# Hybrid transformer block: attention, mLSTM mixer, product-key expert layer

A Trainium2 kernel in Tile, and a series of changes to it. Each change is traced through the code, then its result is given.

The kernel streams weight slabs of 128 × 1024 through `strm`, splits each into a high and a low part and accumulates the products in PSUM, one `step` per unit of `run`. Work that belongs between the matmuls waits in three lists: `later` for deferred evacuations, `side` for costed entries paced by `pace[0]`, and `rows_todo` for the row work of the first 32 tokens. Those 32 tokens gather expert rows into six `slab` buffers, while the other 224 tokens use a dense grid `W` of 128 expert blocks in which each element becomes gate times Gelu. `W[0]` is `wA` with 80 blocks and `W[1]` holds the remaining 48, opened only after the top-k pool `tk` is closed. The order of the Python calls fixes the data dependencies, and the framework adds the semaphore waits for them.

## The inputs

The reference program's inputs, by name, type and shape:

~~~text
x: float32 [1, 256, 2048]
norm_mix_g: float32 [1, 2048]
w_in: float32 [1, 2048, 9736]
b_in: float32 [1, 9736]
conv_w: float32 [1, 4, 2048]
conv_b: float32 [1, 2048]
q_norm_g: float32 [1, 64]
k_norm_g: float32 [1, 64]
sinks: float32 [1, 16]
ml_norm_g: float32 [1, 1024]
w_proj_att: float32 [1, 1024, 2048]
w_proj_ml: float32 [1, 1024, 2048]
w_out: float32 [1, 2048, 2048]
norm_ffn_g: float32 [1, 2048]
w_peer_q: float32 [1, 2048, 2048]
peer_keys: float32 [1, 8, 2, 128, 128]
peer_u: float32 [1, 16384, 2048]
peer_v: float32 [1, 16384, 2048]
~~~

## The kernel

This version passes the check below. Parts that the changes do not touch are left out, as marked.

~~~python
from contextlib import ExitStack
import concourse.bass as bass
import concourse.tile as tile
from concourse import mybir
from concourse._compat import with_exitstack
from concourse.masks import make_identity
F32 = mybir.dt.float32
F32R = mybir.dt.float32r
U32 = mybir.dt.uint32
I32 = mybir.dt.int32
AF = mybir.ActivationFunctionType
OP = mybir.AluOpType
AX = mybir.AxisListType
PSUM = bass.MemoryType.PSUM
DRAM = bass.MemoryType.DRAM
P = 128
T = 256
NT = T // P
D = 2048
KT = D // P
AH, AKV, DH = 16, 4, 64
MH, MD = 4, 256
PH, NK, TOPK = 8, 128, 16
NE = NK
EPS = 1e-6
NEG = -1e30
LOW = -3.0e38
HU = 1024
QU = 512
SP = 32
ND = T - SP
PARTS = P // SP
HD = D // PARTS
ROW = 0.75
@with_exitstack
def hybrid_block_kernel(ctx: ExitStack, tc: tile.TileContext, a, out):
    nc = tc.nc
    V, S, G, PE = nc.vector, nc.scalar, nc.gpsimd, nc.tensor
    cst = ctx.enter_context(tc.tile_pool(name="cst", bufs=1))
    strm = ctx.enter_context(tc.tile_pool(name="strm", bufs=4))
    xx = ctx.enter_context(tc.tile_pool(name="xx", bufs=1))
    dram = ctx.enter_context(tc.tile_pool(name="dram", bufs=1, space=DRAM))
    pmm = ctx.enter_context(tc.tile_pool(name="pmm", bufs=4, space=PSUM))
    psd = ctx.enter_context(tc.tile_pool(name="psd", bufs=4, space=PSUM))
    def pool(stack, name, bufs=1):
        return stack.enter_context(tc.tile_pool(name=name, bufs=bufs, reuse_waits="tile"))
    S.preload_act_table_set("natural_log_exp_and_others")
    ident = cst.tile([P, P], F32, name="ident")
    make_identity(nc, ident)
    ones = cst.tile([P, P], F32, name="ones")
    V.memset(ones, 1.0)
    rb = cst.tile([P, T], F32, name="rb")
    rcol = cst.tile([P, NT], F32, name="rcol")
    gcol = cst.tile([P, 2 * KT], F32, name="gcol")
    nc.sync.dma_start(gcol, a["gcol"])
    def rows(src, n):
        return bass.AP(tensor=src.tensor, offset=src.offset, ap=[[0, P], [1, n]])
    def rsqrt_(dst, src, tmp, n):
        V.tensor_scalar(src, src, 1.0 / n, EPS, op0=OP.mult, op1=OP.add)
        S.activation(dst, src, AF.Ln)
        S.activation(dst, dst, AF.Exp, scale=-0.5)
        V.tensor_mul(tmp, dst, dst)
        V.tensor_mul(tmp, tmp, src)
        V.tensor_scalar(tmp, tmp, -0.5, 1.5, op0=OP.mult, op1=OP.add)
        V.tensor_mul(dst, dst, tmp)
    def sigm(dst, src, nbias=0.0):
        S.activation(dst, src, AF.Exp, scale=-1.0, bias=nbias)
        V.tensor_scalar(dst, dst, 1.0, 1e38, op0=OP.add, op1=OP.min)
        sh = list(dst.shape)
        r = wk.tile(sh, F32, name=f"sr{sh[1]}", bufs=2)
        S.activation(r, dst, AF.Ln)
        S.activation(r, r, AF.Exp, scale=-1.0)
        V.tensor_mul(dst, dst, r)
        V.scalar_tensor_tensor(dst, dst, 2.0, r, op0=OP.subtract, op1=OP.mult, reverse0=True)
    def split(hi, lo, src):
        S.activation(hi, src, AF.Copy)
        V.tensor_sub(lo, src, hi.bitcast(F32))
    def load(src):
        raw = strm.tile([P, HU], F32, name="raw")
        nc.sync.dma_start(raw, src)
        return raw
    def parts_of(raw):
        hi = strm.tile([P, HU], F32R, name="hi", bufs=2)
        lo = strm.tile([P, HU], F32R, name="lo", bufs=2)
        split(hi, lo, raw)
        return hi, lo
# ... lines 87 to 89 left out
    def cost(x):
        return x[0] if isinstance(x, tuple) else 1.0
    def tick():
        x = side.pop(0)
        f = x[1] if isinstance(x, tuple) else x
        if callable(f):
            f()
        elif next(f, f) is None:
            side.insert(min(1, len(side)), x)
    def flush():
        while later:
            later.pop(0)()
    def drain():
        flush()
        while side:
            tick()
    def step(parts, consume, rate):
# ... lines 107 to 118 left out
        while side and pace[0] >= cost(side[0]):
            pace[0] -= cost(side[0])
            tick()
    def run(units, rate=1.0):
        ready = None
        for u in units:
            nxt = (parts_of(load(u[0])), u[1])
            if ready:
                step(*ready, rate)
            ready = nxt
        if ready:
            step(*ready, rate)
    def ws_units(src, X, evac, kts=KT):
        st = {}
        per = HU // P
        def consume(h):
            def f(parts):
                if h == 0:
                    st["ps"] = pmm.tile([P, QU], F32, name="mm")
                ps = st["ps"]
                hi, lo = parts
                for j in range(per):
                    k = h * per + j
                    w = slice(j * P, (j + 1) * P)
                    PE.matmul(ps, hi[:, w], X[:, k].rearrange("p s t -> p (s t)"), start=(k == 0), stop=False)
                for j in range(per):
                    k = h * per + j
                    w = slice(j * P, (j + 1) * P)
                    PE.matmul(ps[:, :T], lo[:, w], X[:, k, 0], start=False, stop=(k == kts - 1))
                if h == kts // per - 1:
                    evac(ps)
            return f
        return [(src[:, h * HU:(h + 1) * HU], consume(h)) for h in range(kts // per)]
    def wm_units(src, X, evac, pre):
# ... lines 153 to 155 left out
        def consume(h):
            def f(parts):
                if h == 0:
                    st["ps"] = [pmm.tile([P, QU], F32, name="mm") for _ in range(NT)]
                    pre()
                hi, lo = [[part[:, q * QU:(q + 1) * QU] for q in range(per)] for part in parts]
                todo = [(q, t) for q in range(per) for t in range(NT)]
                for q, t in todo:
                    k = h * per + q
                    ts = slice(t * P, (t + 1) * P)
                    PE.matmul(st["ps"][t], xh[:, k, ts], hi[q], start=(k == 0), stop=False)
                    PE.matmul(st["ps"][t], xl[:, k, ts], hi[q], start=False, stop=False)
                for q, t in todo:
                    k = h * per + q
                    ts = slice(t * P, (t + 1) * P)
                    PE.matmul(st["ps"][t], xh[:, k, ts], lo[q], start=False, stop=(k == KT - 1))
                if h == KT // per - 1:
                    for t in range(NT):
                        evac(t, st["ps"][t])
            return f
        return [(src[:, h * HU:(h + 1) * HU], consume(h)) for h in range(KT // per)]
    def total(dst, a_, b_):
        S.activation(dst, b_, AF.Copy)
        V.tensor_add(dst, a_, dst)
    def finish_norm(acc):
        ps = psd.tile([P, QU], F32, name="sd")
        PE.matmul(ps[:, :T], ones, acc, start=True, stop=True)
        nv = wk.tile([P, T], F32, name="nv", tag="b1", bufs=NB["b1"])
        nsc = wk.tile([P, T], F32, name="nsc", tag="b1", bufs=NB["b1"])
        S.activation(nv, ps[:, :T], AF.Copy)
        rsqrt_(rb, nv, nsc, D)
        pc = psd.tile([P, QU], F32, name="sd")
# ... lines 188 to 190 left out
    x1d = dram.tile([T, D], F32, name="x1d")
    xgd = dram.tile([P, KT, ND], F32, name="xgd")
    exd = dram.tile([SP, PH * TOPK], F32, name="exd")
    X = xx.tile([P, KT, 2, T], F32R, name="X")
    mixer = ExitStack()
    mg = pool(mixer, "mg", 1)
    acol = mg.tile([P, 2 * KT * 6 + 2 * KT], F32, name="acol")
# ... lines 198 to 203 left out
    at = mg.tile([P, KT // 2, 2, T], F32R, name="at")
    mlx = mg.tile([P, KT // 2, 2, T], F32R, name="mlx")
    sqa = mg.tile([P, T], F32, name="sqa")
    wk = pool(mixer, "wk", 2)
    NB = {"b4": 4, "b2": 3, "b1": 6}
    mixs = ExitStack()
    mix = pool(mixs, "mix", 1)
    nbg = mg.tile([P, 2 * KT], F32, name="nbg")
    def load_x(c):
        xt = wk.tile([P, 4, T], F32, name="xt", tag="b4", bufs=NB["b4"])
        nc.sync.dma_start(xt, a["xT"][:, c * 4:(c + 1) * 4])
        return xt
    def norm_x(c):
        xt = xts[c]
        for j in range(4):
            k = c * 4 + j
            sq = wk.tile([P, T], F32, name="sq", tag="b1", bufs=NB["b1"])
# ... lines 221 to 228 left out
            xg = wk.tile([P, T], F32, name="xg", tag="b1", bufs=NB["b1"])
            V.tensor_scalar(xg, xt[:, j], gcol[:, k:k + 1], None, op0=OP.mult)
            split(X[:, k, 0], X[:, k, 1], xg)
    bgt = mix.tile([2 * MH, 1], F32, name="bgt")
    diff = mix.tile([P, P], F32, name="diff")
    tri = mix.tile([P, P], F32, name="tri")
    mskT = mix.tile([P, P], F32, name="mskT")
    msk = mix.tile([P, 2, P], F32, name="msk")
    sel = mix.tile([MH, MH, P], F32, name="sel")
    snk = mix.tile([P, AH], F32, name="snk")
# ... lines 239 to 247 left out
    gt = mix.tile([P, NT, 2 * MH], F32, name="gt")
    cc = mix.tile([P, 3, MH], F32, name="cc")
    em = mix.tile([P, NT, MH], F32, name="em")
    mr = [mix.tile([MH, 3, P], F32, name=f"mr{i}") for i in range(2)]
    mrow = mr[1]
    def evac_if(ps):
        rows_ = mix.tile([2 * MH, T], F32, name="ifr")
# ... lines 255 to 258 left out
        def turn_gates():
            gps = psd.tile([P, QU], F32, name="sd")
            for t in range(NT):
                PE.transpose(gps[:, t * 8:t * 8 + 8], rows_[:, t * P:(t + 1) * P], ident[:2 * MH, :2 * MH])
            V.tensor_copy(gt, gps[:, 0:16].rearrange("p (t g) -> p t g", g=8))
            side.append(gate_chain())
        later.append(turn_gates)
    def gate_chain():
        fg = gt[:, :, 4:8]
        ig = gt[:, :, 0:4]
        lf = mix.tile([P, NT, MH], F32, name="lf")
        lft = mix.tile([P, NT, MH], F32, name="lft")
# ... lines 271 to 277 left out
        bps = psd.tile([P, QU], F32, name="sd")
# ... lines 279 to 281 left out
        bt = mix.tile([P, NT, MH], F32, name="bt")
# ... lines 283 to 286 left out
        cps = psd.tile([P, QU], F32, name="sd")
# ... lines 288 to 291 left out
        r0 = mix.tile([MH, 1], F32, name="r0")
# ... lines 293 to 304 left out
        mps = psd.tile([P, QU], F32, name="sd")
# ... lines 306 to 310 left out
    zqk = mix.tile([P, KT, T + 3], F32, name="zqk")
    G.memset(zqk[:, :, 0:3], 0.0)
    mqk = zqk[:, :, 3:]
    def conv(n):
        z = zqk[:, n]
        ac = wk.tile([P, T], F32, name="ac", tag="b1", bufs=NB["b1"])
        S.activation(ac, z[:, 0:T], AF.Identity, bias=cb[:, n:n + 1], scale=cw[:, n, 0:1])
        for j in range(1, 4):
            V.scalar_tensor_tensor(ac, z[:, j:j + T], cw[:, n, j:j + 1], ac, op0=OP.mult, op1=OP.add)
        e = wk.tile([P, T], F32, name="e", tag="b1", bufs=NB["b1"])
        sigm(e, ac)
        V.tensor_mul(mqk[:, n], ac, e)
    def evac_conv(n):
        def f(ps):
            total(mqk[:, n], ps[:, :T], ps[:, T:])
            V.tensor_mul(mqk[:, n], mqk[:, n], rb)
            later.append(lambda: S.activation(mqk[:, n], mqk[:, n], AF.Identity, bias=bz[:, n:n + 1]))
            side.append(lambda: conv(n))
        return f
# ... lines 330 to 358 left out
    aqk = mix.tile([P, NT, 1280], F32, name="aqk", tag="aqk")
    av = mix.tile([P, NT, 256], F32, name="av")
    v1 = mix.tile([P, NT, MH, MD + 1], F32, name="v1")
    V.memset(v1[:, :, :, MD:MD + 1], 1.0)
    bt_cur = {}
    def pre_bias(b):
        def f():
            t = wk.tile([P, QU], F32, name="bb")
            nc.sync.dma_start(t, rows(a["bm"][b:b + 1], QU))
            bt_cur[b] = t
        return f
# ... lines 370 to 372 left out
            def stt(dst, sl):
                V.scalar_tensor_tensor(dst, ps[:, sl] if len(dst.shape) == 2 else
                                       ps[:, sl].rearrange("p (h d) -> p h d", d=MD),
                                       rcol[:, t:t + 1],
                                       bb[:, sl] if len(dst.shape) == 2 else
                                       bb[:, sl].rearrange("p (h d) -> p h d", d=MD),
                                       op0=OP.mult, op1=OP.add)
# ... lines 380 to 393 left out
    NQ = AH + AKV
    ss = mix.tile([P, NT, NQ], F32, name="ss")
    sst = mix.tile([P, NT, NQ], F32, name="sst")
    rq = mix.tile([P, NT, NQ], F32, name="rq")
    for t in range(NT):
        for g in range(5):
            sqt = wk.tile([P, 4, DH], F32, name="sq", tag="b1", bufs=NB["b1"])
            src = aqk[:, t, g * 256:(g + 1) * 256].rearrange("p (h d) -> p h d", d=DH)
            S.activation(sqt, src, AF.Square)
            V.tensor_reduce(ss[:, t, g * 4:(g + 1) * 4], sqt, axis=AX.X, op=OP.add)
    rsqrt_(rq, ss, sst, DH)
    qkT = mg.tile([P, AH // 2 + AKV, T], F32, name="qkT", tag="gA")
    qT = qkT[:, 0:AH // 2]
    kT = qkT[:, AH // 2:]
    for t in range(NT):
        ts = slice(t * P, (t + 1) * P)
        for g in range(4):
            src = aqk[:, t, g * 256:(g + 1) * 256].rearrange("p (h d) -> p h d", d=DH)
            V.tensor_mul(src, src, rq[:, t, g * 4:(g + 1) * 4].unsqueeze(2).to_broadcast([P, 4, DH]))
            ps = psd.tile([P, QU], F32, name="sd")
            for j in range(2):
                PE.transpose(ps[:, j * P:(j + 1) * P], aqk[:, t, g * 256 + j * P:g * 256 + (j + 1) * P], ident)
            S.activation(qT[:, 2 * g:2 * g + 2, ts], ps[:, 0:T].rearrange("p (j q) -> p j q", q=P),
                         AF.Copy, scale=qg)
        kd = wk.tile([P, AKV, 2, DH], F32, name="kd", tag="b2", bufs=NB["b2"])
        ksrc = aqk[:, t, 1024:1280].rearrange("p (h d) -> p h d", d=DH)
        for j in range(2):
            V.tensor_mul(kd[:, :, j], ksrc, rq[:, t, AH:NQ].unsqueeze(2).to_broadcast([P, AKV, DH]))
        ps = psd.tile([P, QU], F32, name="sd")
        for j in range(AKV):
            PE.transpose(ps[:, j * P:(j + 1) * P], kd[:, j].rearrange("p a d -> p (a d)"), ident)
        S.activation(kT[:, :, ts], ps.rearrange("p (j q) -> p j q", q=P), AF.Copy, scale=kg)
    def attend(t, g):
        ts = slice(t * P, (t + 1) * P)
        k0 = 0 if t else P
        nk = T - k0
        s2 = wk.tile([P, 4, T], F32, name="s2", tag="b4", bufs=NB["b4"])
        for hp in range(2):
            ps = psd.tile([P, QU], F32, name="sd")
# ... lines 433 to 438 left out
            V.scalar_tensor_tensor(
                s2[:, hp::2, k0:], ps.rearrange("p (j k) -> p j k", k=T)[:, :, k0:],
                DH ** -0.5,
                msk.rearrange("p b k -> p (b k)")[:, k0:].unsqueeze(1).to_broadcast([P, 2, nk]),
                op0=OP.mult, op1=OP.add)
        yield
        mx = wk.tile([P, 3, 4], F32, name="mx")
        V.tensor_reduce(mx[:, 0], s2[:, :, k0:], axis=AX.X, op=OP.max)
        V.tensor_max(mx[:, 0], mx[:, 0], snk[:, g * 4:(g + 1) * 4])
        V.tensor_sub(mx[:, 1], snk[:, g * 4:(g + 1) * 4], mx[:, 0])
        V.tensor_scalar(mx[:, 0], mx[:, 0], -1.0, None, op0=OP.mult)
        S.activation(mx[:, 1], mx[:, 1], AF.Exp)
        for h in range(4):
            S.activation(s2[:, h, k0:], s2[:, h, k0:], AF.Exp, bias=mx[:, 0, h:h + 1],
                         accum_out=mx[:, 2, h:h + 1])
        V.tensor_add(mx[:, 2], mx[:, 2], mx[:, 1])
# ... lines 455 to 457 left out
        po = psd.tile([P, QU], F32, name="sd")
        blocks = range(k0 // P, NT)
        for kb in blocks:
            pt = psd.tile([P, QU], F32, name="sd")
# ... lines 462 to 464 left out
            pT = wk.tile([P, 4, P], F32, name="pT", tag="b2", bufs=NB["b2"])
            S.activation(pT, pt.rearrange("p (h q) -> p h q", q=P), AF.Copy)
            yield
            tv = kb if t else 0
# ... lines 469 to 474 left out
        split(at[:, 2 * g:2 * g + 2, 0, ts], at[:, 2 * g:2 * g + 2, 1, ts], pov)
    side += [attend(t, g) for t in range(NT) for g in range(AKV)]
    mo = mix.tile([P, NT, MH * MD], F32, name="mo", tag="aqk")
    units = []
    for b in range(3, 7):
        units += wm_units(a["w_tok"][b], X, evac_wm(b), pre_bias(b))
    run(units, 1.75)
    drain()
    mlg = mix.tile([P, MH * MD], F32, name="mlg")
    nc.sync.dma_start(mlg, rows(a["mlg"], MH * MD))
# ... lines 485 to 489 left out
    def mlstm_head(h):
        pm = psd.tile([P, QU], F32, name="sd")
        PE.matmul(pm[:, 0:T], sel[:, h], mrow[:, 0:NT].rearrange("h t q -> h (t q)"), start=True, stop=True)
        yield
        dT = wk.tile([P, 3, P], F32, name="dT")
        for j, t in ((0, 0), (1, 1)):
            V.scalar_tensor_tensor(dT[:, j], pm[:, t * P:(t + 1) * P], -1.0, mskT, op0=OP.mult, op1=OP.add)
            S.activation(dT[:, j], dT[:, j], AF.Exp, bias=cc[:, j, h:h + 1])
        S.activation(dT[:, 2], pm[:, P:T], AF.Exp, bias=cc[:, 2, h:h + 1], scale=-1.0)
        yield
        ps = psd.tile([P, QU], F32, name="sd")
# ... lines 501 to 507 left out
        yield
        sc = MD ** -0.5
        V.scalar_tensor_tensor(dT[:, 0], ps[:, 0:P], sc, dT[:, 0], op0=OP.mult, op1=OP.mult)
        V.scalar_tensor_tensor(dT[:, 2], ps[:, P:T], sc, dT[:, 2], op0=OP.mult, op1=OP.mult)
        V.scalar_tensor_tensor(dT[:, 1], ps[:, T:T + P], sc, dT[:, 1], op0=OP.mult, op1=OP.mult)
        hv = wk.tile([P, NT, MD], F32, name="hv", tag="b2", bufs=NB["b2"])
        sm = wk.tile([P, 4, NT], F32, name="sm")
        yield
        for t in range(NT):
            pn = psd.tile([P, QU], F32, name="sd")
# ... lines 518 to 525 left out
            V.tensor_copy(sm[:, 1, t:t + 1], pn[:, MD:MD + 1])
            V.tensor_scalar(den, sm[:, 1, t:t + 1], -1.0, None, op0=OP.mult)
            V.tensor_max(den, den, sm[:, 1, t:t + 1])
            V.tensor_max(den, den, em[:, t, h:h + 1])
            V.reciprocal(den, den)
            V.tensor_scalar(hv[:, t], pn[:, 0:MD], den, None, op0=OP.mult)
            sq = wk.tile([P, T], F32, name="sq", tag="b1", bufs=NB["b1"])
            S.activation(sq, hv[:, t], AF.Square, accum_out=sm[:, 2, t:t + 1])
        rsqrt_(sm[:, 0], sm[:, 2], sm[:, 1], MD)
        for t in range(NT):
            V.scalar_tensor_tensor(hv[:, t], hv[:, t], sm[:, 0, t:t + 1], mo[:, t, h * MD:(h + 1) * MD],
                                   op0=OP.mult, op1=OP.mult)
        yield
        pt = psd.tile([P, QU], F32, name="sd")
# ... lines 540 to 544 left out
        split(mlx[:, 2 * h:2 * h + 2, 0], mlx[:, 2 * h:2 * h + 2, 1], ptv)
    side += [mlstm_head(h) for h in range(MH)]
    gA = mg.tile([P, KT, T], F32, name="gA", tag="gA")
    def sig(dst, ps, n):
        total(dst, ps[:, :T], ps[:, T:])
        V.tensor_mul(dst, dst, rb)
        later.append(lambda: sigm(dst, dst, nbg[:, n:n + 1]))
    def evac_gA(n):
        return lambda ps: sig(gA[:, n], ps, n)
    gm = {}
    def evac_gM(n):
        def f(ps):
            gm[n] = wk.tile([P, T], F32, name="gm", tag="b1", bufs=NB["b1"])
            sig(gm[n], ps, KT + n)
        return f
    def evac_pA(n):
        def f(ps):
            s = wk.tile([P, T], F32, name="pa", tag="b1", bufs=NB["b1"])
            total(s, ps[:, :T], ps[:, T:])
            V.tensor_mul(gA[:, n], s, gA[:, n])
        return f
    def evac_pM(n):
        def f(ps):
            s = wk.tile([P, T], F32, name="pm", tag="b1", bufs=NB["b1"])
            total(s, ps[:, :T], ps[:, T:])
            V.tensor_mul(gm[n], s, gm[n])
            V.tensor_add(gm[n], gm[n], gA[:, n])
            split(mx_[:, n, 0], mx_[:, n, 1], gm[n])
        return f
# ... lines 574 to 576 left out
    for n in range(KT):
        units += ws_units(a["w_pa"][n], at, evac_pA(n), kts=KT // 2)
    run(units, 1.0)
    drain()
    mixs.close()
    late = pool(mixer, "late", 1)
    mx_ = late.tile([P, KT, 2, T], F32R, name="mx_")
    units = []
    for n in range(KT + 1):
# ... lines 586 to 590 left out
        units += ws_units(a["w_pm"][n], mlx, evac_pM(n), kts=KT // 2)
    run(units)
    X2 = xx.tile([P, KT, 2, T], F32R, name="X")
    stage = {}
    def turn_x1(n, x1, so):
        pt = psd.tile([P, QU], F32, name="sd")
# ... lines 597 to 603 left out
    def evac_out(n):
        def f(ps):
            if n % 4 == 0:
                stage["x"] = wk.tile([P, 4, T], F32, name="xt", tag="b4", bufs=NB["b4"])
                nc.sync.dma_start(stage["x"], a["xT"][:, n:n + 4])
                stage["o"] = wk.tile([P, NT, QU], F32, name="xo", tag="b4", bufs=NB["b4"])
# ... lines 610 to 612 left out
            sq = wk.tile([P, T], F32, name="sq", tag="b1", bufs=NB["b1"])
            S.activation(sq, x1, AF.Square)
            if n == 0:
                G.tensor_copy(sqa, sq)
            else:
                G.tensor_add(sqa, sqa, sq)
            xg = wk.tile([P, T], F32, name="xg", tag="b1", bufs=NB["b1"])
            V.tensor_scalar(xg, x1, gcol[:, KT + n:KT + n + 1], None, op0=OP.mult)
            split(X2[:, n, 0], X2[:, n, 1], xg)
            S.dma_start(xgd[:, n], xg[:, SP:])
            later.append(lambda so=stage["o"]: turn_x1(n, x1, so))
        return f
    units = []
    for n in range(KT):
        units += ws_units(a["w_o"][n], mx_, evac_out(n))
    run(units)
    flush()
    finish_norm(sqa)
    mixer.close()
    exc = pool(ctx, "exc", 1)
    NS = PH * TOPK
    iot = ones
    G.iota(iot, pattern=[[1, P]], base=0, channel_multiplier=0, allow_small_or_imprecise_dtypes=True)
    gT = exc.tile([P, T], F32, name="gT")
    i0T = exc.tile([P, T], F32, name="i0T")
    i1T = exc.tile([P, T], F32, name="i1T")
    part = exc.tile([P, 1], F32, name="part")
    for c in range(PARTS):
        V.memset(part[c * SP:(c + 1) * SP], float(c))
    pair = exc.tile([P, SP], F32, name="pair")
    V.tensor_reduce(pair, ident.rearrange("p (c t) -> p t c", c=PARTS), axis=AX.X, op=OP.add)
    NSL = 6
    slab = [exc.tile([P, HD], F32, name=f"slab{j}") for j in range(NSL)]
    NA = 80
    wA = exc.tile([P, NA, ND], F32, name="wA")
    eb = pool(ctx, "eb", 2)
    def load_xg():
        nc.sync.dma_start(wA[:, 0:KT], xgd)
    def norm_xg(c):
        xs = wA[:, 4 * c:4 * c + 4]
        V.tensor_mul(xs, xs, rb[:, SP:].unsqueeze(1).to_broadcast([P, 4, ND]))
    load_xg()
    second = []
    tks = ExitStack()
    tk = pool(tks, "tk", 1)
    keysT = tk.tile([P, 2 * PH, NK], F32, name="keysT", tag="keysT")
    nc.sync.dma_start(keysT, a["keysT"])
    sc = tk.tile([P, NT, 2 * PH, NK], F32, name="sc")
    st_ = tk.tile([P, NT, 2 * PH, TOPK], F32, name="st_")
    it_ = tk.tile([P, NT, 2 * PH, TOPK], U32, name="it_")
    itf = tk.tile([P, NT, 2 * PH, TOPK], F32, name="itf")
    def top16(vals, ov, oi):
        V.max(out=ov[:, 0:8], in_=vals)
        V.max_index(oi[:, 0:8], ov[:, 0:8], vals)
        V.match_replace(vals, ov[:, 0:8], vals, LOW)
        V.max(out=ov[:, 8:16], in_=vals)
        V.max_index(oi[:, 8:16], ov[:, 8:16], vals)
    def score(n, q):
        p2 = psd.tile([P, QU], F32, name="sd")
        for t in range(NT):
            PE.matmul(p2[:, t * NK:(t + 1) * NK], q[:, t * P:(t + 1) * P], keysT[:, n], start=True, stop=True)
        def take():
            S.activation(sc[:, :, n], p2[:, 0:NT * NK].rearrange("p (t k) -> p t k", k=NK), AF.Copy)
            later.append(rank)
        def rank():
            for t in range(NT):
                (side, second)[t].append((1.7, lambda t=t: top16(sc[:, t, n], st_[:, t, n], it_[:, t, n])))
        later.append(take)
    def evac_q(n):
        def g(ps):
            q = eb.tile([P, T], F32, name="z")
            total(q, ps[:, :T], ps[:, T:])
            V.tensor_mul(q, q, rb)
            later.append(lambda: score(n, q))
        return lambda ps: later.append(lambda: g(ps))
    W = [wA, None]
    def wv(i):
        return W[0][:, i] if i < NA else W[1][:, i - NA]
    done = {"tok": 0, "e": 0}
    def sum_u(i, ps):
        z = eb.tile([P, ND], F32, name="z")
        total(z, ps[:, :ND], ps[:, ND:2 * ND])
        later.append(lambda: act_u(i, z))
    def act_u(i, z):
        k = done["tok"]
        if k < ND:
            S.activation(wv(i)[:, k:], z[:, k:], AF.Gelu)
        if k > 0:
            S.activation(z[:, :k], z[:, :k], AF.Gelu)
            V.tensor_mul(wv(i)[:, :k], wv(i)[:, :k], z[:, :k])
        done["e"] = i + 1
    own = {}
    def u_units(i0, i1):
        st = {}
        per = HU // P
        def consume(i, h):
            def f(parts):
                Xn = own["Xn"]
                if h == 0:
                    st["ps"] = pmm.tile([P, QU], F32, name="mm")
                ps = st["ps"]
                hi, lo = parts
                for j in range(per):
                    k = h * per + j
                    w = slice(j * P, (j + 1) * P)
                    PE.matmul(ps[:, :2 * ND], hi[:, w], Xn[:, k].rearrange("p s t -> p (s t)"),
                              start=(k == 0), stop=False)
                for j in range(per):
                    k = h * per + j
                    w = slice(j * P, (j + 1) * P)
                    PE.matmul(ps[:, :ND], lo[:, w], Xn[:, k, 0], start=False, stop=(k == KT - 1))
                if h == KT // per - 1:
                    later.append(lambda: sum_u(i, ps))
            return f
        return [(a["u"][i][:, h * HU:(h + 1) * HU], consume(i, h)) for i in range(i0, i1) for h in range(KT // per)]
    E0 = 58
    a16 = tk.tile([P, TOPK], F32, name="a16")
    G.iota(a16, pattern=[[1, TOPK]], base=0, channel_multiplier=0, allow_small_or_imprecise_dtypes=True)
    ts_ = tk.tile([P, PH, TOPK], F32, name="ts_")
    po_ = tk.tile([P, PH, TOPK], U32, name="po_")
    ab = tk.tile([P, 2, PH, TOPK], U32, name="ab")
    abf = tk.tile([P, 2, PH, TOPK], F32, name="abf")
    pf = tk.tile([P, PH, TOPK], F32, name="pf")
    iv = tk.tile([P, 3, NS], F32, name="iv")
    gs = tk.tile([P, 2, PH], F32, name="gs")
    NC = 4 * TOPK + 12 * 4
    def pick16(t, h):
        cd = tk.tile([P, NC], F32, name="cd", bufs=2)
        s0, s1 = st_[:, t, 2 * h], st_[:, t, 2 * h + 1]
        for o, a0, a1, nb in ((0, 0, 4, TOPK), (4 * TOPK, 4, TOPK, 4)):
            n = a1 - a0
            V.tensor_tensor(cd[:, o:o + n * nb].rearrange("p (a b) -> p a b", b=nb),
                            s0[:, a0:a1].unsqueeze(2).to_broadcast([P, n, nb]),
                            s1[:, 0:nb].unsqueeze(1).to_broadcast([P, n, nb]), op=OP.add)
        top16(cd, ts_[:, h], po_[:, h])
    def decode(t):
        V.tensor_copy(itf[:, t], it_[:, t])
        V.tensor_scalar(ab[:, 0], po_, 4, None, op0=OP.logical_shift_right)
        V.tensor_scalar(ab[:, 1], po_, 2, None, op0=OP.logical_shift_right)
        V.tensor_copy(abf, ab)
        V.tensor_copy(pf, po_)
        fa, fb = abf[:, 0], abf[:, 1]
        V.scalar_tensor_tensor(fa, fb, -12.0, fa, op0=OP.add, op1=OP.max)
        V.scalar_tensor_tensor(fb, fa, -16.0, pf, op0=OP.mult, op1=OP.add)
        V.scalar_tensor_tensor(pf, fa, -4.0, pf, op0=OP.mult, op1=OP.add)
        V.scalar_tensor_tensor(fb, pf, -48.0, fb, op0=OP.add, op1=OP.max)
    HG = PH // 2
    def lookup(t, c, g):
        hs = slice(g * HG, (g + 1) * HG)
        sh = [P, HG, TOPK, TOPK]
        oh = own["oh"][:, g]
        V.tensor_tensor(oh, abf[:, c, hs].unsqueeze(3).to_broadcast(sh),
                        a16.unsqueeze(1).unsqueeze(1).to_broadcast(sh), op=OP.is_equal)
        src = itf[:, t].rearrange("p (h c) k -> p c h k", c=2)[:, c, hs]
        G.tensor_mul(oh, oh, src.unsqueeze(2).to_broadcast(sh))
        yield
        V.tensor_reduce(iv[:, c, g * HG * TOPK:(g + 1) * HG * TOPK], oh, axis=AX.X, op=OP.add)
    def gates(t):
        gv = iv[:, 2].rearrange("p (h k) -> p h k", k=TOPK)
        V.tensor_sub(gv, ts_, ts_[:, :, 0:1].to_broadcast([P, PH, TOPK]))
        S.activation(gv, gv, AF.Exp)
        V.tensor_reduce(gs[:, 0], gv, axis=AX.X, op=OP.add)
        V.reciprocal(gs[:, 1], gs[:, 0])
        V.tensor_mul(gv, gv, gs[:, 1].unsqueeze(2).to_broadcast([P, PH, TOPK]))
    def turn(t):
        later.append(lambda: turn_pe(t))
    def turn_pe(t):
        pi = psd.tile([P, QU], F32, name="sd")
        for c in range(3):
            PE.transpose(pi[:, c * P:(c + 1) * P], iv[:, c], ident)
        V.tensor_copy(i0T[:, t * P:(t + 1) * P], pi[:, 0:P])
        V.tensor_copy(i1T[:, t * P:(t + 1) * P], pi[:, P:2 * P])
        V.tensor_copy(gT[:, t * P:(t + 1) * P], pi[:, 2 * P:3 * P])
    tables = {"u": a["ur"], "v": a["v"].rearrange("e (c d) -> (e c) d", d=HD)}
    def turn_to_grid():
        own["Xn"] = xx.tile([P, KT, 2, ND], F32R, name="X")
        for c in range(KT // 4):
            k = slice(4 * c, 4 * c + 4)
            split(own["Xn"][:, k, 0], own["Xn"][:, k, 1], wA[:, k])
    own["x"] = exc.tile([P, HD], F32, name="ox")
    own["ixf"] = slab[NSL - 2][:, 0:NS]
    own["dots"] = exc.tile([P, NS], F32, name="odots")
    own["ix"] = exc.tile([P, NS], U32, name="oix")
    own["zt"] = exc.tile([P, SP], F32, name="ozt")
    def fetch(table, s):
        ix = own["ix"]
        G.indirect_dma_start(out=slab[s % NSL], out_offset=None, in_=tables[table],
                             in_offset=bass.IndirectOffsetOnAxis(ap=ix[:, s:s + 1], axis=0))
    def quarter_rows(dst, src):
        for c in range(PARTS):
            G.dma_start(dst[c * SP:(c + 1) * SP], src[:, c * HD:(c + 1) * HD])
    def own_x():
        quarter_rows(own["x"], x1d[0:SP])
        g = a["grow"]
        quarter_rows(slab[NSL - 1], bass.AP(tensor=g.tensor, offset=g.offset, ap=[[0, SP], [1, D]]))
    def own_index():
        V.tensor_mul(own["x"], own["x"], slab[NSL - 1])
        ef = tk.tile([SP, NS], F32, name="ef")
        V.scalar_tensor_tensor(ef, iv[0:SP, 0], float(NK), iv[0:SP, 1], op0=OP.mult, op1=OP.add)
        G.dma_start(exd, ef)
        for c in range(PARTS):
            G.dma_start(own["ixf"][c * SP:(c + 1) * SP], exd)
    def own_rows():
        V.tensor_scalar(own["ixf"], own["ixf"], float(PARTS), part, op0=OP.mult, op1=OP.add)
        V.tensor_copy(own["ix"], own["ixf"])
        for s in range(NSL):
            fetch("u", s)
        rows_todo.extend([lambda s=s: dot(s) for s in range(NS)])
    def dot(s):
        sl = slab[s % NSL]
        (V.scalar_tensor_tensor(sl, sl, 1.0, own["x"], op0=OP.mult, op1=OP.mult,
                                    accum_out=own["dots"][:, s:s + 1]))
        if s + NSL < NS:
            fetch("u", s + NSL)
    def own_weights():
        zt, wt, wgt = own["zt"], slab[0][:, 0:NS], own["dots"]
        zp = psd.tile([P, QU], F32, name="sd")
        PE.matmul(zp[:, 0:SP], own["dots"], pair, start=True, stop=True)
        yield
        V.tensor_mul(zt, zp[:, 0:SP], rb[:, 0:SP])
        S.activation(zt, zt, AF.Gelu)
        V.tensor_mul(wt.rearrange("p (c t) -> p c t", c=PARTS), zt.unsqueeze(1).to_broadcast([P, PARTS, SP]),
                     gT[:, 0:SP].unsqueeze(1).to_broadcast([P, PARTS, SP]))
        yield
        wp = psd.tile([P, QU], F32, name="sd")
        PE.transpose(wp[:, 0:NS], wt, ident)
        V.tensor_copy(wgt, wp[:, 0:NS])
        for s in range(NSL):
            fetch("v", s)
    def add_row(s):
        w = own["dots"][:, s:s + 1]
        if s == 0:
            (V.tensor_scalar(own["x"], slab[0], w, None, op0=OP.mult))
        else:
            (V.scalar_tensor_tensor(own["x"], slab[s % NSL], w, own["x"], op0=OP.mult, op1=OP.add))
        if s + NSL < NS:
            fetch("v", s + NSL)
    def choose():
        own["oh"] = tk.tile([P, 2, HG, TOPK, TOPK], F32, name="oh", tag="keysT")
        for t in range(NT):
            if t:
                side.extend(second)
            side.extend([(1.9, lambda t=t, h=h: pick16(t, h)) for h in range(PH)])
            side.extend([(2.6, lambda t=t: decode(t)), (0.9, lambda t=t: gates(t))])
            side.extend([(1.2, lookup(t, c, g)) for c in range(2) for g in range(2)])
            side.append((1.3, lambda t=t: turn(t)))
            if t == 0:
                side.extend([(1.0, own_index)] + [(1.0, lambda: None)] * 4 + [(0.5, own_rows)])
        own_x()
    def first(f, u):
        def g(parts):
            f()
            u[1](parts)
        return (u[0], g)
    row_rate[0] = 0.5
    in_order = tc.manual_schedule()
    in_order.__enter__()
    units = []
    for n in range(2 * PH):
        units += ws_units(a["w_pq"][n], X2, evac_q(n))
    ue = u_units(0, E0)
    ue[0] = first(turn_to_grid, ue[0])
    ue[4] = first(choose, ue[4])
    for c in range(KT // 4):
        units[20 + 2 * c] = first(lambda c=c: norm_xg(c), units[20 + 2 * c])
    run(units + ue, 1.1)
    drain()
    tks.close()
    wpool = pool(ctx, "wpool", 1)
    W[1] = wpool.tile([P, NE - NA, ND], F32, name="wB")
    TG = 4
    def scatter(t0):
        A = eb.tile([P, TG, NK], F32, name="A")
        B = eb.tile([P, TG, NK], F32, name="B")
        V.tensor_tensor(A, iot.unsqueeze(1).to_broadcast([P, TG, NK]),
                        i0T[:, t0:t0 + TG].unsqueeze(2).to_broadcast([P, TG, NK]), op=OP.is_equal)
        for j in range(TG):
            t = t0 + j
            G.tensor_scalar(B[:, j], iot, i1T[:, t:t + 1], gT[:, t:t + 1], op0=OP.is_equal, op1=OP.mult)
        yield
        ps = psd.tile([P, TG, NK], F32, name="sd")
        for j in range(TG):
            PE.matmul(ps[:, j], B[:, j], A[:, j], start=True, stop=True)
        yield
        m = done["e"]
        c0 = t0 - SP
        for s, (lo, hi) in enumerate(((0, NA), (NA, NE))):
            for x0, x1, mul in ((lo, min(max(m, lo), hi), True), (max(min(m, hi), lo), hi, False)):
                if x1 <= x0:
                    continue
                dst = W[s][:, x0 - lo:x1 - lo, c0:c0 + TG]
                src = ps[:, :, x0:x1].rearrange("p t i -> p i t")
                if mul:
                    V.tensor_mul(dst, src, dst)
                else:
                    S.activation(dst, src, AF.Copy)
        done["tok"] = c0 + TG
    side += [(0.7, scatter(t0)) for t0 in range(SP, T, TG)]
    left = 2 * (NE - E0) - 6
    row_rate[0] = len(rows_todo) / left
    row_rate[0] = len(rows_todo) / (left - 4)
    rate2 = (ROW * len(rows_todo) + 2.1 * len(side)) / left
    units2 = u_units(E0, NE)
    NB2 = HU // P
    NR = 8
    EG = 4
    ring = xx.tile([P, NR, 2, ND], F32R, name="X")
# ... lines 920 to 923 left out
    oT = [eb.tile([P, 2, ND], F32, name="oT", tag="AB"[j % 2]) for j in range(NB2 // 2)]
# ... lines 925 to 927 left out
    def load_x1():
        nc.sync.dma_start(x1[0:n0, 0], x1d[SP:P])
        nc.sync.dma_start(x1[:, 1], x1d[P:T])
        for c in range(PARTS):
            nc.sync.dma_start(x1s[c * SP:(c + 1) * SP], x1d[0:SP, c * HD:(c + 1) * HD])
    acc = {}
    def split_w(i):
        e = slice(i % NR, i % NR + EG)
        src = W[0][:, i:i + EG] if i < NA else W[1][:, i - NA:i - NA + EG]
        split(ring[:, e, 0], ring[:, e, 1], src)
    def v_consume(i, h):
        def f(parts):
            if i == 0:
                acc[h] = [(psd, pmm)[j % 2].tile([P, QU], F32, name=("sd", "mm")[j % 2]) for j in range(NB2)]
            if i % EG == 1:
                split_w((i - 1 + EG) % NE)
            hi, lo = parts
            both = ring[:, i % NR].rearrange("p s t -> p (s t)")
            for j in range(NB2):
                PE.matmul(acc[h][j][:, :2 * ND], hi[:, j * P:(j + 1) * P], both, start=(i == 0), stop=False)
            for j in range(NB2):
                PE.matmul(acc[h][j][:, :ND], lo[:, j * P:(j + 1) * P], ring[:, i % NR, 0],
                          start=False, stop=(i == NE - 1))
            if i == NE - 1:
                for j in range(NB2):
                    total(outT[h][j], acc[h][j][:, :ND], acc[h][j][:, ND:2 * ND])
        return f
    def finish(q):
        for t in range(NT):
            n = n0 if t == 0 else P
            pt = (psd, pmm)[t].tile([P, QU], F32, name=("sd", "mm")[t])
            for b in range(4):
                src = outT[q // 2][q % 2 * 4 + b]
                PE.transpose(pt[0:n, b * P:(b + 1) * P], src[:, 0:n] if t == 0 else src[:, n0:], ident)
            o = x1[0:n, t, q * QU:(q + 1) * QU]
            V.tensor_add(o, pt[0:n], o)
            nc.sync.dma_start(out[SP:P, q * QU:(q + 1) * QU] if t == 0 else out[P:T, q * QU:(q + 1) * QU], o)
    def own_out():
        V.tensor_add(own["x"], own["x"], x1s)
        for c in range(PARTS):
            nc.sync.dma_start(out[0:SP, c * HD:(c + 1) * HD], own["x"][c * SP:(c + 1) * SP])
    units = [(a["v"][i * P:(i + 1) * P, h * HU:(h + 1) * HU], v_consume(i, h)) for h in range(2) for i in range(NE)]
    def begin_v():
        flush()
        while side or later:
            drain()
        split_w(0)
    def end_dots():
        while rows_todo:
            rows_todo.pop(0)()
    def begin_rows():
        rows_todo.extend([lambda s=s: add_row(s) for s in range(NS)])
        row_rate[0] = NS / (len(units) - 24)
        pace[1] = 0.0
    ow = own_weights()
    units2[-9] = first(end_dots, units2[-9])
    for j, f in ((-7, lambda: next(ow)), (-5, lambda: next(ow)), (-3, lambda: next(ow, None))):
        units2[j] = first(f, units2[j])
    units[0] = first(begin_v, units[0])
    units[1] = first(begin_rows, units[1])
    units[NE + 40] = first(load_x1, units[NE + 40])
    units[-3] = first(own_out, units[-3])
    run(units2 + units, rate2)
    flush()
    assert not rows_todo
    for q in range(4):
        finish(q)
    in_order.__exit__(None, None, None)
def kernel(**inputs):
    import numpy as np
    import concourse.bacc as bacc
    from concourse.bass_utils import run_bass_kernel_spmd
    z = {k: np.asarray(v)[0] for k, v in inputs.items()}
    cut = np.cumsum([0, 1024, 256, 256, 1024, 1024, 1024, 1024, 4, 4, 4096])
    w, b = z["w_in"], z["b_in"]
    def cols(m, i, j=None):
        return m[..., cut[i]:cut[i + 1 if j is None else j]]
    def stat(m):
        k, n = m.shape
        return np.ascontiguousarray(
            m.reshape(k // P, P, n // P, P).transpose(2, 1, 0, 3)).reshape(n // P, P, k)
    def col(v):
        return v.reshape(-1, P).T
    wt = np.concatenate([cols(w, 0, 3), cols(w, 5, 7)], axis=1)
    bm = np.concatenate([cols(b, 0, 3), cols(b, 5, 7)])
    cw = z["conv_w"]
    acol = np.concatenate([
        col(cols(b, 3, 5)),
        cw.reshape(4, KT, P).transpose(2, 1, 0).reshape(P, KT * 4),
        col(z["conv_b"]),
        col(cols(b, 9)),
        np.tile(z["q_norm_g"], 2)[:, None], np.tile(z["k_norm_g"], 2)[:, None],
        np.zeros((P, 94), np.float32)], axis=1)
    arrays = {
        "xT": z["x"].T.reshape(KT, P, T).transpose(1, 0, 2),
        "gcol": np.concatenate([col(z["norm_mix_g"]), col(z["norm_ffn_g"])], axis=1),
        "acol": acol,
        "w_if": stat(np.pad(cols(w, 7, 9), ((0, 0), (0, P - 8))))[0],
        "bgt": cols(b, 7, 9)[:, None],
        "sinks": z["sinks"][None],
        "mlg": z["ml_norm_g"][None],
        "w_qk": stat(cols(w, 3, 5)),
        "w_g": stat(cols(w, 9)),
        "w_tok": wt.reshape(KT, P, 7, QU).transpose(2, 1, 0, 3).reshape(7, P, KT * QU),
        "bm": bm.reshape(7, QU),
        "w_pa": stat(z["w_proj_att"]),
        "w_pm": stat(z["w_proj_ml"]),
        "w_o": stat(z["w_out"]),
        "w_pq": stat(z["w_peer_q"]),
        "keysT": z["peer_keys"].reshape(2 * PH, NK, P).transpose(2, 0, 1),
        "u": z["peer_u"].reshape(NE, P, KT, P).transpose(0, 3, 2, 1).reshape(NE, P, D),
        "ur": z["peer_u"].reshape(PARTS * NE * P, HD),
        "grow": z["norm_ffn_g"][None],
        "v": z["peer_v"],
    }
    arrays = {k: np.ascontiguousarray(v) for k, v in arrays.items()}
    nc = bacc.Bacc("TRN2", target_bir_lowering=False, num_devices=1)
    aps = {k: nc.dram_tensor(k, v.shape, mybir.dt.from_np(v.dtype), kind="ExternalInput").ap()
           for k, v in arrays.items()}
    o = nc.dram_tensor("out", (T, D), F32, kind="ExternalOutput").ap()
    with tile.TileContext(nc) as tc:
        hybrid_block_kernel(tc, aps, o)
    r = run_bass_kernel_spmd(nc, [arrays], core_ids=[0])
    return r.results[0]["out"].reshape(1, T, D)
~~~

## The check

Each version is built for the chip and then run in the instruction-level simulator with its race detector on. The run must end, and the outputs must be finite and agree with the reference within bounds. A version can fail by a data race (a PSUM bank conflict among them), a semaphore race, a deadlock, NaN or inf, wrong values, a read of memory that it has not written, or a refusal by the build. The simulator fills memory that was never written with NaN and refuses most reads of bytes that still belong to an earlier tile. Tile gives a tile its slot at its first write; tiles of one tag take their slots in the order in which the code first writes them, while other ready work may be reordered; a deadlock over slots is found when the kernel is built.

## Change 1, to the kernel above

This one passes the check and is taken as given; a later change starts from it.

~~~diff
--- before.py
+++ after.py
@@ -634,6 +634,7 @@
     iot = ones
     G.iota(iot, pattern=[[1, P]], base=0, channel_multiplier=0, allow_small_or_imprecise_dtypes=True)
     gT = exc.tile([P, T], F32, name="gT")
+    ngT = exc.tile([P, T], F32, name="ngT")
     i0T = exc.tile([P, T], F32, name="i0T")
     i1T = exc.tile([P, T], F32, name="i1T")
     part = exc.tile([P, 1], F32, name="part")
@@ -651,7 +652,7 @@
     def norm_xg(c):
         xs = wA[:, 4 * c:4 * c + 4]
         V.tensor_mul(xs, xs, rb[:, SP:].unsqueeze(1).to_broadcast([P, 4, ND]))
-    load_xg()
+    side += [(0.1, load_xg)] + [(1.0, lambda c=c: norm_xg(c)) for c in range(KT // 4)]
     second = []
     tks = ExitStack()
     tk = pool(tks, "tk", 1)
@@ -671,13 +672,9 @@
         p2 = psd.tile([P, QU], F32, name="sd")
         for t in range(NT):
             PE.matmul(p2[:, t * NK:(t + 1) * NK], q[:, t * P:(t + 1) * P], keysT[:, n], start=True, stop=True)
-        def take():
-            S.activation(sc[:, :, n], p2[:, 0:NT * NK].rearrange("p (t k) -> p t k", k=NK), AF.Copy)
-            later.append(rank)
-        def rank():
-            for t in range(NT):
-                (side, second)[t].append((1.7, lambda t=t: top16(sc[:, t, n], st_[:, t, n], it_[:, t, n])))
-        later.append(take)
+        S.activation(sc[:, :, n], p2[:, 0:NT * NK].rearrange("p (t k) -> p t k", k=NK), AF.Copy)
+        for t in range(NT):
+            (side, second)[t].append((1.7, lambda t=t: top16(sc[:, t, n], st_[:, t, n], it_[:, t, n])))
     def evac_q(n):
         def g(ps):
             q = eb.tile([P, T], F32, name="z")
@@ -775,14 +772,14 @@
         V.reciprocal(gs[:, 1], gs[:, 0])
         V.tensor_mul(gv, gv, gs[:, 1].unsqueeze(2).to_broadcast([P, PH, TOPK]))
     def turn(t):
-        later.append(lambda: turn_pe(t))
-    def turn_pe(t):
         pi = psd.tile([P, QU], F32, name="sd")
         for c in range(3):
             PE.transpose(pi[:, c * P:(c + 1) * P], iv[:, c], ident)
         V.tensor_copy(i0T[:, t * P:(t + 1) * P], pi[:, 0:P])
-        V.tensor_copy(i1T[:, t * P:(t + 1) * P], pi[:, P:2 * P])
+        V.tensor_scalar(i1T[:, t * P:(t + 1) * P], pi[:, P:2 * P], -1.0, None, op0=OP.mult)
         V.tensor_copy(gT[:, t * P:(t + 1) * P], pi[:, 2 * P:3 * P])
+        V.tensor_scalar(ngT[:, t * P:(t + 1) * P], pi[:, 2 * P:3 * P], -1.0, None, op0=OP.mult)
+    keep = tc.keep_in_program_order
     tables = {"u": a["ur"], "v": a["v"].rearrange("e (c d) -> (e c) d", d=HD)}
     def turn_to_grid():
         own["Xn"] = xx.tile([P, KT, 2, ND], F32R, name="X")
@@ -796,8 +793,8 @@
     own["zt"] = exc.tile([P, SP], F32, name="ozt")
     def fetch(table, s):
         ix = own["ix"]
-        G.indirect_dma_start(out=slab[s % NSL], out_offset=None, in_=tables[table],
-                             in_offset=bass.IndirectOffsetOnAxis(ap=ix[:, s:s + 1], axis=0))
+        keep(G.indirect_dma_start(out=slab[s % NSL], out_offset=None, in_=tables[table],
+                                  in_offset=bass.IndirectOffsetOnAxis(ap=ix[:, s:s + 1], axis=0)))
     def quarter_rows(dst, src):
         for c in range(PARTS):
             G.dma_start(dst[c * SP:(c + 1) * SP], src[:, c * HD:(c + 1) * HD])
@@ -857,7 +854,7 @@
             side.extend([(1.2, lookup(t, c, g)) for c in range(2) for g in range(2)])
             side.append((1.3, lambda t=t: turn(t)))
             if t == 0:
-                side.extend([(1.0, own_index)] + [(1.0, lambda: None)] * 4 + [(0.5, own_rows)])
+                side.extend([(1.0, own_index)] + [(1.0, lambda: None)] * 3 + [(0.5, own_rows)])
         own_x()
     def first(f, u):
         def g(parts):
@@ -865,17 +862,15 @@
             u[1](parts)
         return (u[0], g)
     row_rate[0] = 0.5
-    in_order = tc.manual_schedule()
-    in_order.__enter__()
+    dve_order = tc.manual_schedule(engines={mybir.EngineType.DVE})
+    dve_order.__enter__()
     units = []
     for n in range(2 * PH):
         units += ws_units(a["w_pq"][n], X2, evac_q(n))
     ue = u_units(0, E0)
     ue[0] = first(turn_to_grid, ue[0])
-    ue[4] = first(choose, ue[4])
-    for c in range(KT // 4):
-        units[20 + 2 * c] = first(lambda c=c: norm_xg(c), units[20 + 2 * c])
-    run(units + ue, 1.1)
+    ue[2] = first(choose, ue[2])
+    run(units + ue, 1.0)
     drain()
     tks.close()
     wpool = pool(ctx, "wpool", 1)
@@ -888,7 +883,8 @@
                         i0T[:, t0:t0 + TG].unsqueeze(2).to_broadcast([P, TG, NK]), op=OP.is_equal)
         for j in range(TG):
             t = t0 + j
-            G.tensor_scalar(B[:, j], iot, i1T[:, t:t + 1], gT[:, t:t + 1], op0=OP.is_equal, op1=OP.mult)
+            S.activation(B[:, j], iot, AF.Square, bias=i1T[:, t:t + 1])
+            S.activation(B[:, j], B[:, j], AF.Relu, bias=gT[:, t:t + 1], scale=ngT[:, t:t + 1])
         yield
         ps = psd.tile([P, TG, NK], F32, name="sd")
         for j in range(TG):
@@ -910,9 +906,10 @@
     side += [(0.7, scatter(t0)) for t0 in range(SP, T, TG)]
     left = 2 * (NE - E0) - 6
     row_rate[0] = len(rows_todo) / left
-    row_rate[0] = len(rows_todo) / (left - 4)
-    rate2 = (ROW * len(rows_todo) + 2.1 * len(side)) / left
-    units2 = u_units(E0, NE)
+    run(u_units(E0, NE), (ROW * len(rows_todo) + 2.1 * len(side)) / left)
+    drain()
+    while rows_todo:
+        rows_todo.pop(0)()
     NB2 = HU // P
     NR = 8
     EG = 4
@@ -967,32 +964,20 @@
         for c in range(PARTS):
             nc.sync.dma_start(out[0:SP, c * HD:(c + 1) * HD], own["x"][c * SP:(c + 1) * SP])
     units = [(a["v"][i * P:(i + 1) * P, h * HU:(h + 1) * HU], v_consume(i, h)) for h in range(2) for i in range(NE)]
-    def begin_v():
-        flush()
-        while side or later:
-            drain()
-        split_w(0)
-    def end_dots():
-        while rows_todo:
-            rows_todo.pop(0)()
-    def begin_rows():
-        rows_todo.extend([lambda s=s: add_row(s) for s in range(NS)])
-        row_rate[0] = NS / (len(units) - 24)
-        pace[1] = 0.0
     ow = own_weights()
-    units2[-9] = first(end_dots, units2[-9])
-    for j, f in ((-7, lambda: next(ow)), (-5, lambda: next(ow)), (-3, lambda: next(ow, None))):
-        units2[j] = first(f, units2[j])
-    units[0] = first(begin_v, units[0])
-    units[1] = first(begin_rows, units[1])
+    next(ow), next(ow), next(ow, None)
+    split_w(0)
+    rows_todo += [lambda s=s: add_row(s) for s in range(NS)]
+    row_rate[0] = NS / (len(units) - 12)
+    pace[1] = 0.0
     units[NE + 40] = first(load_x1, units[NE + 40])
     units[-3] = first(own_out, units[-3])
-    run(units2 + units, rate2)
+    run(units)
     flush()
     assert not rows_todo
     for q in range(4):
         finish(q)
-    in_order.__exit__(None, None, None)
+    dve_order.__exit__(None, None, None)
 def kernel(**inputs):
     import numpy as np
     import concourse.bacc as bacc
~~~

## Change 2, to the kernel above

~~~diff
--- before.py
+++ after.py
@@ -910,7 +910,6 @@
     side += [(0.7, scatter(t0)) for t0 in range(SP, T, TG)]
     left = 2 * (NE - E0) - 6
     row_rate[0] = len(rows_todo) / left
-    row_rate[0] = len(rows_todo) / (left - 4)
     rate2 = (ROW * len(rows_todo) + 2.1 * len(side)) / left
     units2 = u_units(E0, NE)
     NB2 = HU // P
~~~

The change deletes the second assignment to `row_rate[0]`, so the remaining `dot` entries are paced over `left` steps instead of `left - 4`. Two things are to be checked: whether every `dot` has been issued before `own_weights` reads `own["dots"]`, and whether each `slab` buffer is read by its `dot` before a later `fetch` overwrites it.

`own_rows` fills `rows_todo` with `dot(0)` to `dot(127)`, and the `drain()` before `tks.close()` leaves no `side` entry unrun, `own_rows` included. With `E0 = 58`, `left` is 2 × 70 − 6 = 134 and `units2` has 140 units. At `units2[-9]`, index 131, `end_dots` runs `while rows_todo:` and pops whatever the slower pace has left. `own_weights` starts at `units2[-7]`, index 133, and `begin_rows` adds `add_row` entries only at `units[1]`. All 128 columns of `own["dots"]` are therefore issued before its matmul, which waits for those VectorE writes.

`dot(s)` uses `sl = slab[s % NSL]` first and only then calls `fetch("u", s + NSL)`; with `NSL = 6` both name the same buffer. That order lies inside one entry, so no pace can turn it round, and each `dot` reads a gather issued earlier. The last row in `slab[0]` is 126. `wt` takes that buffer at index 135, after `end_dots`, and `fetch("v", s)` follows the transpose that reads `wt`.

Verdict: it passes the check.

Result: the version passed the check.

## Change 3, on top of change 1

~~~diff
--- before.py
+++ after.py
@@ -722,7 +722,7 @@
                     later.append(lambda: sum_u(i, ps))
             return f
         return [(a["u"][i][:, h * HU:(h + 1) * HU], consume(i, h)) for i in range(i0, i1) for h in range(KT // per)]
-    E0 = 58
+    E0 = 66
     a16 = tk.tile([P, TOPK], F32, name="a16")
     G.iota(a16, pattern=[[1, TOPK]], base=0, channel_multiplier=0, allow_small_or_imprecise_dtypes=True)
     ts_ = tk.tile([P, PH, TOPK], F32, name="ts_")
~~~

The change raises `E0` from 58 to 66, so eight more expert blocks are computed before `wpool` opens and eight fewer alongside the `scatter` entries. Two things are to be checked: whether every block that `act_u` writes before `W[1]` exists lies inside `wA`, and whether `done["e"]` and `done["tok"]` still give each element of `W` exactly one product of gate and Gelu.

`act_u` writes through `wv(i)`, which picks `W[0][:, i] if i < NA`, and `NA = 80`. `u_units(0, E0)` now covers blocks 0 to 65, and the `flush()` inside `drain()` runs their remaining `later` entries before `wpool` opens. The largest index, 65, is below 80, so none of these writes touches `W[1]` while it is `None`. Blocks 80 to 127 come from `u_units(E0, NE)`, called after `W[1]` is set.

No `scatter` entry exists in the first phase, so blocks 0 to 65 get Gelu in all 224 columns with `done["tok"]` at 0, and `done["e"]` ends at 66. Each of the 56 `scatter` entries then multiplies blocks below `m` and copies the gate into blocks from `m` up; the clamps at 80 leave no gap or overlap. `act_u` multiplies columns below `k` and writes Gelu from `k` on. `tick` finishes the `scatter` entries in `t0` order, so whichever comes first stores its factor and advances its counter, and the other multiplies. `left` is 118, and the following `drain()` finishes both lists, so every element holds one product.

Verdict: it passes the check.

Result: the version passed the check.

## Change 4, on top of change 3

~~~diff
--- before.py
+++ after.py
@@ -869,8 +869,10 @@
         units += ws_units(a["w_pq"][n], X2, evac_q(n))
     ue = u_units(0, E0)
     ue[0] = first(turn_to_grid, ue[0])
-    ue[2] = first(choose, ue[2])
-    run(units + ue, 1.0)
+    ue[4] = first(choose, ue[4])
+    for c in range(KT // 4):
+        units[20 + 2 * c] = first(lambda c=c: norm_xg(c), units[20 + 2 * c])
+    run(units + ue, 1.1)
     drain()
     tks.close()
     wpool = pool(ctx, "wpool", 1)
~~~

The change runs `choose` at `ue[4]` instead of `ue[2]`, attaches a `norm_xg` call to each of four query units, and raises the rate from 1.0 to 1.1. Two things are to be checked: whether every `top16` entry precedes the `pick16` entries that read its result, and whether each block of `wA` is multiplied by `rb` exactly once before `turn_to_grid` splits it.

`score` appends its `top16` entries directly, reached from `evac_q` through the `later` entries for `g` and `score`. The diff leaves that chain alone and moves `choose` from `ue[2]` to `ue[4]`. `side` is popped from the front and `second` is copied inside `choose`, so every entry ahead of `pick16` at `ue[2]` is still ahead of it two units later.

`side` receives `load_xg` and four `norm_xg` entries before any query unit runs, at a cost of 0.1 + 4 × 1.0 = 4.1. At 1.1 per unit, twenty units supply 22, so each block of `wA[:, 0:KT]` has been multiplied by `rb` once before `units[20]`. The new loop then calls `norm_xg(c)` again at units 20, 22, 24 and 26, in place, and nothing reloads `wA` in between.

`turn_to_grid` at `ue[0]` therefore splits `xg` · `rb`². Neither `sum_u` nor `act_u` removes a factor, and `rb` is a token's inverse root mean square, so Gelu receives wrongly scaled sums. Tokens 32 to 255 come out with wrong values.

Verdict: it gives wrong values.

Result: the version gave wrong values.

~~~text
output 0 (1, 256, 2048): relative error 6.345e-01 (under 2e-2 is asked for); farthest at (0, 122, 1436): 2.478949546813965 for 52.74090576171875
~~~
